# A change to a kernel

A Trainium2 kernel in raw Bass. Each change is traced through the code before it is run; then its result is given, and at the end why.

## The inputs

From the reference program:

~~~python
D_MODEL = 1024
BATCH = 1
SEQ = 512
DEPTH = 2
N_A = DEPTH // 2
N_B = DEPTH - N_A
GLA_HEADS = 4
GLA_QK = D_MODEL // 2
GLA_V = D_MODEL
GLA_HEAD_K = GLA_QK // GLA_HEADS
GLA_HEAD_V = GLA_V // GLA_HEADS
GATE_RANK = 16
GATE_TAU = 16.0
GLA_CHUNK = 64
GLA_IN = 2 * GLA_QK + 2 * GLA_V + GATE_RANK
SB_HEADS = 16
SB_HEAD_DIM = D_MODEL // SB_HEADS
BLOCK_Q = 128
D_FF = 4 * D_MODEL
DEEPNORM_ALPHA = (2.0 * DEPTH) ** 0.25
DEEPNORM_BETA = (8.0 * DEPTH) ** -0.25
LN_EPS = 1e-5
RMS_EPS = 1e-6
DEPTH_2 = 1
EPS = 1e-6
D_FF_2 = 4 * D_MODEL
M_HEADS = 4
M_DV = D_MODEL // 8
M_DQK = M_DV // 2
M_CONV = 5
M_CHUNK = 128
A_HEADS = 4
A_NOPE = D_MODEL // 8
A_ROPE = D_MODEL // 16
A_DV = D_MODEL // 8
A_DH = A_NOPE + A_ROPE
Q_LORA = D_MODEL // 4
KV_LORA = D_MODEL // 8
ROPE_THETA = 10000.0
Q_BLOCK = 128
M_QK_W = M_HEADS * M_DQK
M_V_W = M_HEADS * M_DV
N_GATES = 4 * M_HEADS
D_MIX = M_HEADS * M_DV + A_HEADS * A_DV
_drawn_inputs = setup_inputs
def setup_inputs(seed=0):
    out = dict(first_inputs(seed))
    for name, value in second_inputs(seed + 1).items():
        if name != "x":
            out[name + "_2"] = value
    return out
def setup_inputs(seed=0):
    import zlib
    import numpy as np
    out = dict(_drawn_inputs(seed))
    spreads = {}
    factors = {'gla_b_a': 5.54,
     'gla_norm_g': 8.0,
     'g_mix_norm_2': 4.28,
     'conv_b_2': 48.615,
     'g_mlstm_out_2': 37.822,
     'g_cq_2': 8.0,
     'g_ckv_2': 8.0,
     'g_q_2': 8.0,
     'g_k_2': 8.0,
     'g_ffn_norm_2': 9.321}
    for name, (base, spread) in spreads.items():
        noise = np.random.default_rng([zlib.crc32(name.encode()), seed]).standard_normal(out[name].shape)
        drawn = base * np.exp(spread * noise) if base else spread * noise
        out[name] = __import__('jax').numpy.asarray(drawn.astype(out[name].dtype))
    for name, factor in factors.items():
        out[name] = (out[name] * factor).astype(out[name].dtype)
    return out
~~~

## The kernel

This version passes the check below. Parts that the changes do not touch are left out, as marked.

~~~python
from contextlib import ExitStack
import numpy as np
import concourse.bass as bass
from concourse import mybir
F32 = mybir.dt.float32
F32R = mybir.dt.float32r
ALU = mybir.AluOpType
ACT = mybir.ActivationFunctionType
AX = mybir.AxisListType
P = 128
D = 1024
T = 512
C = D // P
TT = T // P
FFQ = 4
ALPHA = 4.0 ** 0.25
LN_EPS, RMS_EPS = 1e-5, 1e-6
GH = 4
GC = 64
SH = 16
MH = 4
AH = 4
RAW = 4
TWO_PI = 2 * np.pi
NEG = -1.0e30
ROUND = 12582912.0
_rest = TWO_PI - 6.28125
_mid = float(np.float16(_rest))
TWO_PI_PARTS = (6.28125, _mid, float(np.float32(_rest - _mid)))
MLP_BLOCKS = 2 * FFQ * C
B_GLA = 0
B_GLA_OUT = B_GLA + 25
B_MLP1 = B_GLA_OUT + C
B_SB = B_MLP1 + MLP_BLOCKS
B_SB_OUT = B_SB + 3 * C
B_MLP2 = B_SB_OUT + C
B_MIX = B_MLP2 + MLP_BLOCKS
B_MIX_OUT = B_MIX + 17
B_MLP3 = B_MIX_OUT + C
NB = B_MLP3 + MLP_BLOCKS
# ... lines 41 to 49 left out
NPAR = _n
NPAR1 = _cols["mixer's"][0]
TRI = [0, 512, 1024, 896]
class Steps:
    def __init__(self, semaphore, noted):
        self.semaphore, self.noted, self.count, self.seen = semaphore, noted, 0, set()
    def did(self, instruction, *name):
        instruction.then_inc(self.semaphore, 1)
        self.count += 1
        if name:
            assert name not in self.seen, name
            self.seen.add(name)
            self.noted[name] = self.count
    def __getitem__(self, name):
        name = name if isinstance(name, tuple) else (name,)
        if name not in self.noted and FINAL:
            raise KeyError(name)
        return self.noted.get(name, 1)
FINAL = []
def build(nc, counts, W, X, PAR, POS, Y, STOP=99):
    with ExitStack() as ctx:
        scopes = [ctx]
        def sb(name, shape, dt=F32):
            return scopes[-1].enter_context(nc.sbuf_tensor(name, shape, dt))
        def sem(name):
            return ctx.enter_context(nc.semaphore(name))
# ... lines 76 to 81 left out
        xh = sb("xh", [P, C, T], F32R)
        xl = sb("xl", [P, C, T], F32R)
# ... lines 84 to 161 left out
        banks = ctx.enter_context(nc.psum_tensor("banks", [P, 8, 512], F32))
        gb = [banks[:, k, :] for k in range(2)]
        def pc(name, a=0, b=None, rows=P):
            o, w = _cols[name]
            tile, o = (par, o) if o < NPAR1 else (par2, o - NPAR1)
            return tile[0:rows, o + a:o + (w if b is None else b)]
# ... lines 168 to 177 left out
        bank_free = [sem(f"bank_free{k}") for k in range(2)]
# ... lines 179 to 182 left out
        pe_step = sem("pe_step")
        act_step = sem("act_step")
        dve_step = sem("dve_step")
        PE = Steps(pe_step, counts[0])
        AS = Steps(act_step, counts[1])
        VS = Steps(dve_step, counts[2])
        NBX = B_SB if STOP == 1 else B_MIX if STOP == 2 else NB
        block = ctx.enter_context(nc.Block())
        def evacuated(eng, b):
            eng.wait_ge(bank_free[b % 2], b // 2 + 1)
        @block.sync
        def _(sp):
# ... lines 195 to 212 left out
        def _(pool):
            nc.gpsimd.memset(zero[:, :], 0.0).then_inc(zero_set, 1)
            pool.wait_ge(zero_set, 1)
            def split(b, r, k, first=False):
                pool.wait_ge(loaded[r], (b // RAW + 1) * 16 if isinstance(b, int) else (b - r) * (16 // RAW) + 16)
                if not first:
                    pool.wait_ge(block_done, b - 1)
                nc.gpsimd.tensor_tensor(
                    whi[k][:, :].rearrange("p (a b) -> p a b", b=T), raw[:, r, :].rearrange("p (a b) -> p a b", b=T),
                    zero[:, :].unsqueeze(1).broadcast_to([P, D // T, T]), ALU.add).then_inc(w_hi_done, 1)
                pool.wait_ge(w_hi_done, b + 1)
                nc.gpsimd.tensor_tensor(wlo[k][:, :], raw[:, r, :], whi[k][:, :].bitcast(F32),
                                        ALU.subtract).then_inc(w_ready, 1)
# ... lines 226 to 234 left out
        def _(pe):
            def product(b, k, free, hi, lo, chunk_ready=None, out=None):
                out = gb[k] if out is None else out
                pe.wait_ge(w_ready, b + 1)
                if free is not None:
                    pe.wait_ge(bank_free[k], free)
                for c in range(C):
                    if chunk_ready:
                        pe.wait_ge(dve_step, chunk_ready[c])
                    w = slice(c * P, c * P + P)
                    pe.matmul(out, whi[k][:, w], hi[:, c, :], start=(c == 0), stop=False)
                    pe.matmul(out, wlo[k][:, w], hi[:, c, :], start=False, stop=False)
                    m = pe.matmul(out, whi[k][:, w], lo[:, c, :], start=False, stop=(c == C - 1))
                m.then_inc(block_done, 1)
            def products(b0, n, hi=xh, lo=xl, chunk_ready=None):
                if n % 2:
                    product(b0, b0 % 2, b0 // 2 if b0 >= 2 else None, hi, lo, chunk_ready)
                    b0, n = b0 + 1, n - 1
                if b0 < 2:
                    for b in range(b0, b0 + 2):
                        product(b, b % 2, b // 2 if b >= 2 else None, hi, lo, chunk_ready)
                    b0, n = b0 + 2, n - 2
                with pe.Fori(0, n // 2) as i:
                    for j in range(2):
                        product(i * 2 + (b0 + j), (b0 + j) % 2, i + (b0 + j) // 2, hi, lo, chunk_ready)
            def mlp(b0, u0, chunk_ready):
                for q in range(FFQ):
                    products(b0, C, xh, xl, chunk_ready)
                    b0 += C
                    if q:
                        pe.wait_ge(hidden_ready, u0 + C * q)
                        products(b0, C, hh[(q - 1) % 2], hl[(q - 1) % 2])
                        b0 += C
                pe.wait_ge(hidden_ready, u0 + C * FFQ)
                products(b0, C, hh[(FFQ - 1) % 2], hl[(FFQ - 1) % 2])
            def norm_sums(name, parts):
                for k, part in enumerate(parts):
                    pe.wait_ge(dve_step, VS[name, "part", k])
                    PE.did(pe.matmul(banks[:, 2 + k, :], pc("ones"), part[:, :], start=True, stop=True),
                           name, "sum", k)
            def program(pe):
                products(B_GLA, 25, chunk_ready=[VS["x split", c] for c in range(C)])
                for t in range(TT):
                    for half in range(2):
                        n = 2 * t + half
                        evacuated(pe, B_GLA + 15)
                        evacuated(pe, B_GLA + 16)
                        if n >= 2:
                            pe.wait_ge(act_step, AS["v turned", n - 2])
                        for c in range(4):
                            m = pe.transpose(banks[:, 2 + n % 2, c * P:c * P + P],
                                             g_vT[:, 4 * half + c, t * P:t * P + P], pc("ident"))
                        PE.did(m, "v turned", n)
                for h in range(GH):
                    evacuated(pe, B_GLA)
                    pe.wait_ge(act_step, AS["v turned", 7])
                    if h:
                        pe.wait_ge(act_step, AS["z", h - 1])
# ... lines 293 to 295 left out
                    def turn_o(n):
                        pe.wait_ge(dve_step, VS["o normed", n])
                        if h and n == 4 * h:
                            pe.wait_ge(dve_step, VS["o gated", h - 1, 1])
                        for e in range(2):
                            m = pe.transpose(banks[:, e, (n % 4) * P:(n % 4) * P + P],
                                             g_on[:, n % 2, e * P:e * P + P], pc("ident"))
                        PE.did(m, "o turned", n)
                    for t in range(TT):
                        n = 4 * h + t
                        ts = slice(t * P, t * P + P)
                        pe.wait_ge(dve_step, VS["k end", h])
                        if n >= 1:
                            pe.wait_ge(dve_step, VS["att masked", n - 1])
                            pe.wait_ge(act_step, AS["k turned", n - 1])
                        PE.did(pe.matmul(banks[:, 3, 0:P], g_kd[:, ts], g_qd[:, ts], start=True, stop=True),
                               "att", n)
                        PE.did(pe.transpose(banks[:, 4, 0:P], g_ke[:, ts], pc("ident")), "k turned", n)
                        pe.wait_ge(act_step, AS["k turned", n])
                        if t == 0:
                            pe.wait_ge(act_step, AS["z", h])
# ... lines 317 to 319 left out
                        m = pe.matmul(banks[:, 7, 0:256], g_ket[0:64, n % 2, :], vs[0:64], start=True, stop=True)
                        if t < 3:
                            m = pe.matmul(banks[:, 2, 0:256], g_ket[64:P, n % 2, :], vs[64:P], start=True, stop=True)
                        PE.did(m, "u", n)
                        pe.wait_ge(dve_step, VS["att masked", n])
                        if n >= 2:
                            pe.wait_ge(dve_step, VS["o normed", n - 2])
                        o = banks[:, 5 + n % 2, 0:256]
                        PE.did(pe.matmul(o, g_att[:, n % 2, :], vs, start=True, stop=True, skip_group_check=True))
                        for k in range(2):
                            c = 2 * t + k
                            if c:
                                pe.wait_ge(dve_step, VS["S", h, c])
                                r = slice(64 * k, 64 * k + 64)
                                PE.did(pe.matmul(o[r], g_qd[:, t * P + 64 * k:t * P + 64 * k + 64], g_S[:, c % 2, :],
                                                 start=False, stop=True, skip_group_check=True), "inter", h, c)
                        if t:
                            turn_o(n - 1)
                    turn_o(4 * h + 3)
                pe.wait_ge(dve_step, VS["o gated", GH - 1, 1])
                products(B_GLA_OUT, C, chunk_ready=[VS["mix1 split", c] for c in range(C)])
                norm_sums("ln1", (s1, s2))
                mlp(B_MLP1, 0, [VS["ln1 split", c] for c in range(C)])
                norm_sums("ln2", (s1, s2))
                if STOP > 1:
                    Z = banks[:, 2:5, :].rearrange("p a b -> p (a b)")
                    R = banks[:, 5:8, :].rearrange("p a b -> p (a b)")
                    def project(c, parts):
                        for part in parts:
                            b = B_SB + 3 * c + part
                            pe.wait_ge(bank_free[(b - 1) % 2], (b - 1) // 2 + 1)
                            if part == 0 and c:
                                pe.wait_ge(act_step, AS["sv turned", c - 1])
                            product(b, b % 2, None, xh, xl,
                                    [VS["ln2 split", k] for k in range(C)] if c == 0 else None, gb[0])
                            if part == 2:
                                evacuated(pe, b)
                                for t in range(TT):
                                    m = pe.transpose(gb[0][:, t * P:t * P + P], t_vT[:, c % 2, t * P:t * P + P],
                                                     pc("ident"))
                                PE.did(m, "sv turned", c)
                    def scores(h):
                        r, c = slice(64 * (h % 2), 64 * (h % 2) + 64), h // 2
                        evacuated(pe, B_SB + 3 * c)
                        evacuated(pe, B_SB + 3 * c + 1)
                        if h:
                            pe.wait_ge(dve_step, VS["sb z", h - 1])
                        for i in range(TT):
                            m = pe.matmul(Z[:, TRI[i]:TRI[i] + T - i * P], t_k[r, c % 2, i * P:i * P + P],
                                          t_q[r, c % 2, i * P:T], start=True, stop=True, skip_group_check=True)
                        PE.did(m, "sb z", h)
                    def sums(h):
                        pe.wait_ge(dve_step, VS["sb sp", h])
                        for i in range(TT):
                            for j in range(i, TT):
                                for part, tile in enumerate((t_sh, t_sl)):
                                    m = pe.matmul(R[:, TRI[i] + (j - i) * P:TRI[i] + T - i * P],
                                                  t_one[:, 1 if j == i else 0, :],
                                                  tile[:, TRI[j]:TRI[j] + T - j * P],
                                                  start=(j == i and part == 0), stop=(j == TT - 1 and part == 1),
                                                  skip_group_check=True)
                        PE.did(m, "sb R", h)
                    def outputs(h):
                        r0, c = 64 * (h % 2), h // 2
                        pe.wait_ge(act_step, AS["sb w", h])
                        if h >= 2:
                            pe.wait_ge(dve_step, VS["sb split", c - 1])
                        for i in range(TT):
                            m = pe.matmul(gb[1][r0:r0 + 64, i * P:T], t_v[:, c % 2, i * P + r0:i * P + r0 + 64],
                                          t_e[:, h % 2, TRI[i]:TRI[i] + T - i * P], start=(i == 0), stop=(i == 3),
                                          skip_group_check=True)
                        PE.did(m, "sb o", h)
                    project(0, (0, 1, 2))
                    scores(0)
                    for h in range(SH):
                        c = h // 2 + 1
                        if c < C:
                            project(c, (2,) if h % 2 else (0, 1))
                        if h + 1 < SH:
                            scores(h + 1)
                        sums(h)
                        if h:
                            outputs(h - 1)
                    outputs(SH - 1)
                    pe.wait_ge(dve_step, VS["sb split", C - 1])
                    products(B_SB_OUT, C, t_oh, t_ol)
                    norm_sums("ln3", (s1, s2))
                    mlp(B_MLP2, 32, [VS["ln3 split", c] for c in range(C)])
                    norm_sums("ln4", (s1, s2))
                if STOP > 2:
                    norm_sums("rms1", (s2,))
                    products(B_MIX, 17, chunk_ready=[VS["rms1 split", c] for c in range(C)])
                    mixer_pe(pe)
                    products(B_MIX_OUT, C, chunk_ready=[VS["mix split", c] for c in range(C)])
                    norm_sums("rms2", (s2,))
                    mlp(B_MLP3, 64, [VS["rms2 split", c] for c in range(C)])
            def mixer_pe(pe):
                pe.wait_ge(par2_in, 16)
                evacuated(pe, B_MIX + 6)
                evacuated(pe, B_MIX + 7)
                for t in range(TT):
                    if t >= 2:
                        pe.wait_ge(act_step, AS["mv turned", t - 2])
                    for h in range(MH):
                        m = pe.transpose(banks[:, 2 + t % 2, h * P:h * P + P], m_vT[:, h, t * P:t * P + P], pc("ident"))
                    PE.did(m, "mv turned", t)
                pe.wait_ge(act_step, AS["mv turned", 3])
                for k, (name, tile) in enumerate((("ml G", m_I), ("ml e", m_u))):
                    pe.wait_ge(*((dve_step, VS["ml G"]) if k == 0 else (act_step, AS["ml e"])))
                    for t in range(TT):
                        m = pe.transpose(banks[:, 2 + k, t * 64:t * 64 + 64], tile[:, t * P:t * P + P],
                                         pc("ident", 0, 64, rows=64))
                    PE.did(m, name)
                pe.wait_ge(dve_step, VS["ml cols"])
                pe.wait_ge(dve_step, VS["ml qk", 3])
                Z = banks[:, 2:5, :].rearrange("p a b -> p (a b)")
                for h in range(MH):
# ... lines 437 to 460 left out
                    for t in range(TT):
                        pe.wait_ge(dve_step, VS["ml hn", h])
                        m = pe.transpose(banks[:, 0, t * P:t * P + P], m_hn[:, t, :], pc("ident"))
                    PE.did(m, "ml hT", h)
                pe.wait_ge(dve_step, VS["la sq"])
# ... lines 466 to 499 left out
                    def turn_p(t):
                        n = 4 * h + t
                        pe.wait_ge(dve_step, VS["la p", n])
                        if n >= 2:
                            pe.wait_ge(act_step, AS["la pT", n - 2])
                        for i in range(TT):
                            m = pe.transpose(banks[:, n % 2, i * P:i * P + P], a_p[:, n % 2, i * P:i * P + P],
                                             pc("ident"))
                        PE.did(m, "la pT", n)
# ... lines 509 to 528 left out
        def _(act):
            def last():
                act.wait_ge(act_step, AS.count)
            def bank(b):
                act.wait_ge(block_done, b + 1)
                return gb[b % 2]
            def mlp(b0, u0):
                for q in range(FFQ):
                    b = b0 + (2 * q - 1 if q else 0) * C
                    u = u0 + C * q
                    with act.Fori(0, C // 2) as i:
                        for j in range(2):
                            act.wait_ge(up_squared, i * 2 + (u + j + 1))
                            act.wait_ge(block_done, i * 2 + (b + j + 1))
                            nc.scalar.activation(relu[:, j, :], gb[(b + j) % 2], ACT.Relu).then_inc(relu_done, 1)
            def squares(name, b0=None, normed=None):
                for c in range(C):
                    if b0 is None:
                        act.wait_ge(act_step, AS[normed, "out", c])
                    else:
                        evacuated(act, b0 + c)
                    if c >= 2:
                        act.wait_ge(dve_step, VS[name, "sq added", c - 2])
                    AS.did(nc.scalar.activation(sq[:, c % 2, :], res[:, c, :], ACT.Square), name, "sq", c)
            def norm(name, g, b, eps, center, split):
                act.wait_ge(dve_step, VS[name, "var"])
                AS.did(nc.scalar.activation(rstd[:, :], tmp2[:, 0, :], ACT.Ln, bias=pc(eps)))
                last()
                AS.did(nc.scalar.activation(rstd[:, :], rstd[:, :], ACT.Exp, scale=-0.5), name, "rstd")
                for c in range(C):
                    act.wait_ge(dve_step, VS[name, "scaled", c])
                    if center:
                        AS.did(nc.scalar.activation(res[:, c, :], tmp[:, c % 2, :], ACT.Identity,
                                                    scale=pc(g[0], g[1] + c, g[1] + c + 1),
                                                    bias=pc(b[0], b[1] + c, b[1] + c + 1)), name, "out", c)
                        if split:
                            last()
                            AS.did(nc.scalar.activation(xh[:, c, :], res[:, c, :], ACT.Copy), name, "hi", c)
                    else:
                        AS.did(nc.scalar.activation(tmp2[:, c % 2, :], tmp[:, c % 2, :], ACT.Copy,
                                                    scale=pc(g[0], g[1] + c, g[1] + c + 1)), name, "out", c)
                        last()
                        AS.did(nc.scalar.activation(xh[:, c, :], tmp2[:, c % 2, :], ACT.Copy), name, "hi", c)
            def mixer_act(act):
                act.dma_start(par2[:, :], PAR[:, NPAR1:NPAR]).then_inc(par2_in, 16)
                for t in range(TT):
                    act.wait_ge(pe_step, PE["mv turned", t])
                    AS.did(nc.scalar.activation(m_v[:, t, :, 0:P], banks[:, 2 + t % 2, :].rearrange(
                        "p (h n) -> p h n", n=P), ACT.Copy), "mv turned", t)
# ... lines 578 to 593 left out
                for h in range(MH):
                    for d in range(2):
# ... lines 596 to 598 left out
                        for i in range(TT):
                            G = m_Gc[:, i, 32 * d + h:32 * d + h + 1]
# ... lines 601 to 643 left out
                for h in range(AH):
                    for side in range(2):
# ... lines 646 to 655 left out
                        last()
                        AS.did(nc.scalar.activation(rstd[:, :], rstd[:, :], ACT.Exp, scale=-0.5), "la nrstd", h, side)
                    for t in range(TT):
                        n = 4 * h + t
# ... lines 660 to 662 left out
                        AS.did(nc.scalar.activation(a_p[:, n % 2, :], banks[:, 6 + n % 2, :], ACT.Exp,
                                                    scale=192 ** -0.5, bias=m_dn[:, n % 2:n % 2 + 1],
                                                    accum_out=m_ss[:, n % 2:n % 2 + 1]), "la e", n)
                        last()
                        AS.did(nc.scalar.activation(m_ss[:, 3:4], m_ss[:, n % 2:n % 2 + 1], ACT.Copy), "la l", n)
                        act.wait_ge(pe_step, PE["la pT", n])
                        if h and t == 0:
                            act.wait_ge(pe_step, PE["la out", h - 1])
                        AS.did(nc.scalar.activation(a_pT[:, :, t * P:t * P + P], banks[:, n % 2, :].rearrange(
                            "p (i t) -> p i t", t=P), ACT.Copy), "la pT", n)
            act.wait_ge(par_in, 16)
            for c in range(C):
                act.wait_ge(x_in[c], 16)
                AS.did(nc.scalar.activation(xh[:, c, :], res[:, c, :], ACT.Copy), "x hi", c)
            b = bank(0)
            nc.scalar.activation(g_a1[:, :], b[0:16, :], ACT.Copy).then_inc(bank_free[0], 1)
            for c in range(C):
                evacuated(act, B_GLA + 17 + c)
                if c >= 2:
                    act.wait_ge(dve_step, VS["g silu", c - 2])
                AS.did(nc.scalar.activation(tmp[:, c % 2, :], g_g[:, c, :], ACT.Sigmoid), "g sig", c)
            for n in range(8):
                act.wait_ge(pe_step, PE["v turned", n])
                AS.did(nc.scalar.activation(g_v[:, n // 2, (n % 2) * 512:(n % 2) * 512 + 512], banks[:, 2 + n % 2, :],
                                            ACT.Copy), "v turned", n)
            for h in range(GH):
                act.wait_ge(pe_step, PE["gate", h])
# ... lines 690 to 692 left out
                last()
                AS.did(nc.scalar.activation(g_e[:, :], g_ab[:, :], ACT.Exp, scale=-1.0))
                last()
                AS.did(nc.scalar.activation(g_e[:, :], g_e[:, :], ACT.Ln, bias=pc("one", 0, 1)), "l", h)
                act.wait_ge(dve_step, VS["to end", h])
                bl = g_b[:, :].rearrange("p (n c) -> p n c", c=GC)[:, :, GC - 1]
                AS.did(nc.scalar.activation(tmp[:, 0, :], g_b[:, :], ACT.Exp, scale=1 / 16.0), "eb", h)
                AS.did(nc.scalar.activation(tmp[:, 1, :], g_b[:, :], ACT.Exp, scale=-1 / 16.0), "enb", h)
                AS.did(nc.scalar.activation(tmp2[:, 1, :], tmp2[:, 0, :], ACT.Exp, scale=1 / 16.0), "ee", h)
                if h:
                    act.wait_ge(dve_step, VS["S", h - 1, 7])
                AS.did(nc.scalar.activation(g_dec[:, :], bl, ACT.Exp, scale=1 / 16.0), "dec", h)
                for t in range(TT):
                    n = 4 * h + t
                    act.wait_ge(pe_step, PE["k turned", n])
                    AS.did(nc.scalar.activation(g_ket[:, n % 2, :], banks[:, 4, 0:P], ACT.Copy),
                           "k turned", n)
                    act.wait_ge(pe_step, PE["inter", h, 2 * t + 1])
                    o = banks[:, 5 + n % 2, 0:256]
                    if n >= 2:
                        act.wait_ge(dve_step, VS["o normed", n - 2])
                    AS.did(nc.scalar.activation(g_junk[:, :], o, ACT.Square, accum_out=g_ss[:, 2 * (n % 2):2 * (n % 2) + 1]))
                    last()
                    s = g_ss[:, 2 * (n % 2):2 * (n % 2) + 1]
                    d = g_ss[:, 2 * (n % 2) + 1:2 * (n % 2) + 2]
                    AS.did(nc.scalar.activation(d, s, ACT.Ln, scale=1 / 256.0, bias=pc("rms_eps")))
                    last()
                    AS.did(nc.scalar.activation(d, d, ACT.Exp, scale=-0.5), "o rstd", n)
            squares("ln1", B_GLA_OUT)
            norm("ln1", ("ln", 0), ("ln", 8), "ln_eps", True, True)
            mlp(B_MLP1, 0)
            squares("ln2", B_MLP1 + 7 * C)
            norm("ln2", ("ln", 16), ("ln", 24), "ln_eps", True, STOP > 1)
            if STOP > 1:
                AS.did(nc.scalar.activation(t_one[:, 0, :], pc("one"), ACT.Copy))
                AS.did(nc.scalar.activation(t_one[:, 1, :], pc("tri"), ACT.Copy), "ones split")
                def v_turned(c):
                    act.wait_ge(pe_step, PE["sv turned", c])
                    if c >= 2:
                        act.wait_ge(pe_step, PE["sb o", 2 * c - 3])
                    AS.did(nc.scalar.activation(t_v[:, c % 2, :], gb[0], ACT.Copy), "sv turned", c)
                def softplus(h):
                    e = t_e[:, h % 2, :]
                    act.wait_ge(dve_step, VS["sb m", h])
                    AS.did(nc.scalar.activation(e, e, ACT.Exp))
                    last()
                    AS.did(nc.scalar.activation(e, e, ACT.Ln, bias=pc("one", 0, 1)), "sb l", h)
                v_turned(0)
                softplus(0)
                for h in range(SH):
                    if h + 1 < SH:
                        softplus(h + 1)
                    if h % 2 and h // 2 + 1 < C:
                        v_turned(h // 2 + 1)
                    act.wait_ge(dve_step, VS["sb lw", h])
                    AS.did(nc.scalar.activation(t_e[:, h % 2, :], t_sp[:, h % 2, :], ACT.Exp), "sb w", h)
                squares("ln3", B_SB_OUT)
                norm("ln3", ("ln", 32), ("ln", 40), "ln_eps", True, True)
                mlp(B_MLP2, 32)
                squares("ln4", B_MLP2 + 7 * C)
                norm("ln4", ("ln", 48), ("ln", 56), "ln_eps", True, False)
            if STOP > 2:
                squares("rms1", normed="ln4")
                norm("rms1", ("gmix", 0), None, "rms_eps", False, True)
                mixer_act(act)
                squares("rms2", B_MIX_OUT)
                norm("rms2", ("gffn", 0), None, "rms_eps", False, True)
                mlp(B_MLP3, 64)
        @block.vector
        def _(dve):
            def last():
                dve.wait_ge(dve_step, VS.count)
            def take(dst, b, scale=1.0, bank=None):
                dve.wait_ge(block_done, b + 1)
                nc.vector.tensor_scalar(dst, gb[b % 2] if bank is None else bank, scale, None, ALU.mult).then_inc(bank_free[b % 2], 1)
            def add_residual(name, b0, alpha, sums):
                for c in range(C):
                    b = b0 + c
                    dve.wait_ge(block_done, b + 1)
                    nc.vector.scalar_tensor_tensor(out=res[:, c, :], in0=res[:, c, :], scalar=alpha, in1=gb[b % 2],
                                                   op0=ALU.mult, op1=ALU.add).then_inc(bank_free[b % 2], 1)
                    evacuated(dve, b)
                    if sums:
                        add_sums(name, c, sums)
            def add_sums(name, c, sums):
                if sums == 2:
                    if c == 0:
                        VS.did(nc.vector.tensor_copy(s1[:, :], res[:, c, :]))
                    else:
                        last()
                        VS.did(nc.vector.tensor_tensor(s1[:, :], s1[:, :], res[:, c, :], ALU.add),
                               *((name, "part", 0) if c == C - 1 else ()))
                dve.wait_ge(act_step, AS[name, "sq", c])
                if c == 0:
# ... lines 787 to 790 left out
                if c == C - 1:
                    last()
                    VS.did(nc.vector.tensor_copy(sq[0:1, 0, 0:2], s2[0:1, 0:2]), name, "part", 1 if sums == 2 else 0)
            def norm(name, center, split):
                if center:
                    dve.wait_ge(pe_step, PE[name, "sum", 0])
                    VS.did(nc.vector.tensor_copy(mean[:, :], banks[:, 2, :]))
                    last()
                    VS.did(nc.vector.tensor_tensor(tmp2[:, 1, :], mean[:, :], mean[:, :], ALU.mult))
                    last()
                    dve.wait_ge(pe_step, PE[name, "sum", 1])
                    VS.did(nc.vector.tensor_tensor(tmp2[:, 0, :], banks[:, 3, :], tmp2[:, 1, :], ALU.subtract))
                    last()
                    VS.did(nc.vector.tensor_scalar(tmp2[:, 0, :], tmp2[:, 0, :], 0.0, None, ALU.max), name, "var")
                else:
                    dve.wait_ge(pe_step, PE[name, "sum", 0])
                    VS.did(nc.vector.tensor_copy(tmp2[:, 0, :], banks[:, 2, :]), name, "var")
                def low(c):
                    dve.wait_ge(act_step, AS[name, "hi", c])
                    src = res[:, c, :] if center else tmp2[:, c % 2, :]
                    VS.did(nc.vector.tensor_tensor(xl[:, c, :], src, xh[:, c, :].bitcast(F32), ALU.subtract),
                           name + " split", c)
                dve.wait_ge(act_step, AS[name, "rstd"])
                for c in range(C):
                    if c >= 2:
                        dve.wait_ge(act_step, AS[name, "out", c - 2])
                    if center:
                        VS.did(nc.vector.tensor_tensor(tmp[:, c % 2, :], res[:, c, :], mean[:, :], ALU.subtract))
                        last()
                        VS.did(nc.vector.tensor_tensor(tmp[:, c % 2, :], tmp[:, c % 2, :], rstd[:, :], ALU.mult),
                               name, "scaled", c)
                    else:
                        VS.did(nc.vector.tensor_tensor(tmp[:, c % 2, :], res[:, c, :], rstd[:, :], ALU.mult),
                               name, "scaled", c)
                    if split and c:
                        low(c - 1)
                if split:
                    low(C - 1)
            def split_pair(c):
                dve.wait_ge(pe_step, PE["sb o", 2 * c + 1])
                VS.did(nc.vector.tensor_copy(t_oh[:, c, :], gb[1]))
                last()
                VS.did(nc.vector.tensor_tensor(t_ol[:, c, :], gb[1], t_oh[:, c, :].bitcast(F32), ALU.subtract),
                       "sb split", c)
            def mlp(b0, u0, alpha, name, sums):
                def down(b, first):
                    with dve.Fori(0, C // 2) as i:
                        for j in range(2):
                            dve.wait_ge(block_done, i * 2 + (b + j + 1))
                            r = res[:, bass.ds(i * 2 + j, 1), :].rearrange("p a t -> p (a t)")
                            nc.vector.scalar_tensor_tensor(
                                out=r, in0=r, scalar=alpha if first else 1.0, in1=gb[(b + j) % 2],
                                op0=ALU.mult, op1=ALU.add).then_inc(bank_free[(b + j) % 2], 1)
                for q in range(FFQ):
                    b = b0 + (2 * q - 1 if q else 0) * C
                    u = u0 + C * q
                    with dve.Fori(0, C // 2) as i:
                        for j in range(2):
                            dve.wait_ge(relu_done, i * 2 + (u + j + 1))
                            nc.vector.scalar_tensor_tensor(out=tmp2[:, j, :], in0=gb[(b + j) % 2], scalar=0.0,
                                                           in1=relu[:, j, :], op0=ALU.max,
                                                           op1=ALU.mult).then_inc(bank_free[(b + j) % 2], 1)
                            dve.wait_ge(bank_free[(b + j) % 2], i + ((b + j) // 2 + 1))
                            h = hh[q % 2][:, bass.ds(i * 2 + j, 1), :].rearrange("p a t -> p (a t)")
                            l = hl[q % 2][:, bass.ds(i * 2 + j, 1), :].rearrange("p a t -> p (a t)")
                            nc.vector.tensor_scalar(h, tmp2[:, j, :], 1.0, None, ALU.mult).then_inc(up_squared, 1)
                            dve.wait_ge(up_squared, i * 2 + (u + j + 3))
                            nc.vector.tensor_tensor(l, tmp2[:, j, :], h.bitcast(F32),
                                                    ALU.subtract).then_inc(hidden_ready, 1)
                    if q:
                        down(b + C, q == 1)
                add_residual(name, b0 + 7 * C, 1.0, sums)
            def split_out(c, src):
                last()
                VS.did(nc.vector.tensor_scalar(xh[:, c, :], src, 1.0, None, ALU.mult))
                last()
                VS.did(nc.vector.tensor_tensor(xl[:, c, :], src, xh[:, c, :].bitcast(F32), ALU.subtract),
                       "mix split", c)
            def mixer_dve(dve):
# ... lines 870 to 880 left out
                nc.vector.tensor_copy(m_kpe[:, :], banks[0:64, (B_MIX + 15) % 2, :])\
                    .then_inc(bank_free[(B_MIX + 15) % 2], 1)
                k = (B_MIX + 16) % 2
                dve.wait_ge(block_done, B_MIX + 17)
                VS.did(nc.vector.tensor_copy(m_F[:, :], banks[0:64, k, :]))
                nc.vector.tensor_copy(m_I[:, :], banks[64:P, k, :]).then_inc(bank_free[k], 1)
                last()
                VS.did(nc.vector.tensor_scalar(m_F[:, :], m_F[:, :], pc("bf", rows=64), None, ALU.add), "ml F")
# ... lines 889 to 928 left out
                Z = banks[:, 2:5, :].rearrange("p a b -> p (a b)")[:, 0:1280]
# ... lines 930 to 1030 left out
            for c in range(C):
                dve.wait_ge(act_step, AS["x hi", c])
                VS.did(nc.vector.tensor_tensor(xl[:, c, :], res[:, c, :], xh[:, c, :].bitcast(F32), ALU.subtract),
                       "x split", c)
            for c in range(8):
                take(g_qk[:, c, :], B_GLA + 1 + c)
            for c in range(C):
                take(g_vT[:, c, :], B_GLA + 9 + c)
            for c in range(C):
                take(g_g[:, c, :], B_GLA + 17 + c)
                if c:
                    dve.wait_ge(act_step, AS["g sig", c - 1])
# ... lines 1043 to 1047 left out
            for h in range(GH):
# ... lines 1049 to 1065 left out
                for t in range(TT):
# ... lines 1067 to 1088 left out
                                                                  scalar=g_dec[:, c:c + 1], in1=u, op0=ALU.mult,
                                                                  op1=ALU.add), "S", h, c + 1)
                    VS.noted[("state", n)] = VS.count
                    dve.wait_ge(act_step, AS["o rstd", n])
                    if n >= 2:
                        dve.wait_ge(pe_step, PE["o turned", n - 2])
                    VS.did(nc.vector.tensor_scalar(g_on[:, n % 2, :], banks[:, 5 + n % 2, 0:256],
                                                   g_ss[:, 2 * (n % 2) + 1:2 * (n % 2) + 2], None, ALU.mult),
                           "o normed", n)
                dve.wait_ge(pe_step, PE["o turned", 4 * h + 3])
                for e in range(2):
                    c = 2 * h + e
                    VS.did(nc.vector.scalar_tensor_tensor(out=tmp2[:, e, :], in0=banks[:, e, :],
                                                          scalar=pc("normg", e, e + 1), in1=g_g[:, c, :],
                                                          op0=ALU.mult, op1=ALU.mult), "o gated", h, e)
                    last()
                    VS.did(nc.vector.tensor_scalar(xh[:, c, :], tmp2[:, e, :], 1.0, None, ALU.mult))
                    last()
                    VS.did(nc.vector.tensor_tensor(xl[:, c, :], tmp2[:, e, :], xh[:, c, :].bitcast(F32),
                                                   ALU.subtract), "mix1 split", c)
            add_residual("ln1", B_GLA_OUT, ALPHA, 2)
            norm("ln1", True, True)
            mlp(B_MLP1, 0, ALPHA, "ln2", 2)
            norm("ln2", True, STOP > 1)
            if STOP > 1:
                Z = banks[:, 2:5, :].rearrange("p a b -> p (a b)")[:, 0:1280]
                R = banks[:, 5:8, :].rearrange("p a b -> p (a b)")[:, 0:1280]
                def take_pair(c, parts):
                    for part in parts:
                        if c >= 2:
                            dve.wait_ge(pe_step, PE["sb o" if part == 2 else "sb z", 2 * c - 3])
                        take((t_q, t_k, t_vT)[part][:, c % 2, :], B_SB + 3 * c + part, 0.125 if part == 0 else 1.0,
                             gb[0])
                def take_scores(h):
                    dve.wait_ge(pe_step, PE["sb z", h])
                    VS.did(nc.vector.tensor_copy(t_z[:, h % 2, :], Z), "sb z", h)
                    last()
                    if h >= 2:
                        dve.wait_ge(pe_step, PE["sb o", h - 2])
                    VS.did(nc.vector.tensor_scalar(t_e[:, h % 2, :], t_z[:, h % 2, :], 40.0, None, ALU.min),
                           "sb m", h)
                def diagonal(tile, mask, op):
                    d = tile.rearrange("p (a b) -> p a b", b=256)[:, 0:5:2, 0:P]
                    VS.did(nc.vector.tensor_tensor(d, d, pc(mask).unsqueeze(1).broadcast_to([P, 3, P]), op))
                    return nc.vector.tensor_tensor(tile[:, 896:1024], tile[:, 896:1024], pc(mask), op)
                def softplus(h):
                    sp = t_sp[:, h % 2, :]
                    dve.wait_ge(act_step, AS["sb l", h])
                    VS.did(nc.vector.tensor_tensor(sp, t_z[:, h % 2, :], t_e[:, h % 2, :], ALU.max))
                    last()
                    VS.did(diagonal(sp, "strict", ALU.mult))
                    last()
                    VS.did(nc.vector.tensor_scalar(t_sh[:, :], sp, 1.0, None, ALU.mult))
                    last()
                    VS.did(nc.vector.tensor_tensor(t_sl[:, :], sp, t_sh[:, :].bitcast(F32), ALU.subtract),
                           "sb sp", h)
                take_pair(0, (0, 1, 2))
                take_scores(0)
                dve.wait_ge(act_step, AS["ones split"])
                for h in range(SH):
                    softplus(h)
                    c = h // 2 + 1
                    if c < C:
                        take_pair(c, (2,) if h % 2 else (0, 1))
                    if h + 1 < SH:
                        take_scores(h + 1)
                    sp = t_sp[:, h % 2, :]
                    dve.wait_ge(pe_step, PE["sb R", h])
                    VS.did(nc.vector.tensor_tensor(sp, t_z[:, h % 2, :], R, ALU.subtract))
                    last()
                    VS.did(diagonal(sp, "neg_sb", ALU.add), "sb lw", h)
                    if h % 2 == 0 and h:
                        split_pair(h // 2 - 1)
                split_pair(C - 1)
                add_residual("ln3", B_SB_OUT, ALPHA, 2)
                norm("ln3", True, True)
                mlp(B_MLP2, 32, ALPHA, "ln4", 2)
                norm("ln4", True, False)
            if STOP > 2:
                for c in range(C):
                    dve.wait_ge(act_step, AS["ln4", "out", c])
                    add_sums("rms1", c, 1)
                norm("rms1", False, True)
                mixer_dve(dve)
                add_residual("rms2", B_MIX_OUT, 1.0, 1)
                norm("rms2", False, True)
                mlp(B_MLP3, 64, 1.0, "last", 0)
            for c in range(C if STOP > 2 else 0):
                VS.did(nc.vector.tensor_copy(tmp2[0:1, 0, c:c + 1], res[0:1, c, 0:1]), "out", c)
            if STOP == 1:
                for c in range(C):
                    dve.wait_ge(act_step, AS["ln2", "out", c])
                    VS.did(nc.vector.tensor_copy(tmp2[0:1, 0, c:c + 1], res[0:1, c, 0:1]), "out", c)
            if STOP == 2:
# ... lines 1183 to 1185 left out
def blocks(w):
    w = np.asarray(w)
    n = w.shape[1] // P
    return w.reshape(C, P, n, P).transpose(2, 1, 0, 3).reshape(n, P, D)
def placed(w, at):
    w = np.asarray(w)
    out = np.zeros((D, P), w.dtype)
    out[:, at] = w
    return blocks(out)
def mlp_stream(up, down):
    up, down = blocks(up), [blocks(np.asarray(down)[q * D:q * D + D]) for q in range(FFQ)]
    parts = [up[0:C]]
    for q in range(1, FFQ):
        parts += [up[q * C:q * C + C], down[q - 1]]
    return np.concatenate(parts + [down[FFQ - 1]])
def chunked(v, rows=P):
    return np.asarray(v).reshape(-1, rows).T
def _dram(**inp):
# ... lines 1204 to 1214 left out
    W = np.ascontiguousarray(np.concatenate(stream))
    par = np.zeros((P, NPAR), np.float32)
    def put(name, a, row=0):
        o, w = _cols[name]
        a = np.asarray(a)
        par[row:row + a.shape[0], o:o + a.shape[1]] = a
# ... lines 1221 to 1270 left out
STOP_AT = 99
def kernel(**inputs):
# ... lines 1273 to 1277 left out
    for second in range(2):
# ... lines 1279 to 1281 left out
        aps = [nc.dram_tensor(n, a.shape, mybir.dt.from_np(a.dtype), kind="ExternalInput").ap()
               for n, a in (("w_stream", W), ("x_t", x), ("params", par), ("pos", pos))]
        y = nc.dram_tensor("y_t", (C, P, T), F32, kind="ExternalOutput").ap()
# ... lines 1285 to 1288 left out
~~~

## The check

Each version is built for the chip and then run in the instruction-level simulator with its race detector on. The run must end, and the outputs must be finite and agree with the reference within bounds. A version can fail by a data race, a semaphore race, a deadlock, NaN or inf, wrong values, a read of memory that it has not written, or a refusal by the build. The simulator fills memory that was never written with NaN and refuses most reads of bytes that still belong to an earlier tile.

## Change 1, to the kernel above

~~~diff
--- before.py
+++ after.py
@@ -344,20 +344,18 @@
                 if STOP > 1:
                     Z = banks[:, 2:5, :].rearrange("p a b -> p (a b)")
                     R = banks[:, 5:8, :].rearrange("p a b -> p (a b)")
-                    def project(c, parts):
-                        for part in parts:
-                            b = B_SB + 3 * c + part
-                            pe.wait_ge(bank_free[(b - 1) % 2], (b - 1) // 2 + 1)
-                            if part == 0 and c:
-                                pe.wait_ge(act_step, AS["sv turned", c - 1])
-                            product(b, b % 2, None, xh, xl,
-                                    [VS["ln2 split", k] for k in range(C)] if c == 0 else None, gb[0])
-                            if part == 2:
-                                evacuated(pe, b)
-                                for t in range(TT):
-                                    m = pe.transpose(gb[0][:, t * P:t * P + P], t_vT[:, c % 2, t * P:t * P + P],
-                                                     pc("ident"))
-                                PE.did(m, "sv turned", c)
+                    def project(c, part):
+                        b = B_SB + 3 * c + part
+                        evacuated(pe, b - 1)
+                        if part == 0 and c:
+                            pe.wait_ge(act_step, AS["sv turned", c - 1])
+                        product(b, b % 2, None, xh, xl,
+                                [VS["ln2 split", k] for k in range(C)] if c == 0 else None, gb[0])
+                    def turn_v(c):
+                        evacuated(pe, B_SB + 3 * c + 2)
+                        for t in range(TT):
+                            m = pe.transpose(gb[0][:, t * P:t * P + P], t_vT[:, c % 2, t * P:t * P + P], pc("ident"))
+                        PE.did(m, "sv turned", c)
                     def scores(h):
                         r, c = slice(64 * (h % 2), 64 * (h % 2) + 64), h // 2
                         evacuated(pe, B_SB + 3 * c)
@@ -389,17 +387,24 @@
                                           t_e[:, h % 2, TRI[i]:TRI[i] + T - i * P], start=(i == 0), stop=(i == 3),
                                           skip_group_check=True)
                         PE.did(m, "sb o", h)
-                    project(0, (0, 1, 2))
+                    for part in range(3):
+                        project(0, part)
+                    turn_v(0)
                     scores(0)
                     for h in range(SH):
                         c = h // 2 + 1
-                        if c < C:
-                            project(c, (2,) if h % 2 else (0, 1))
                         if h + 1 < SH:
                             scores(h + 1)
-                        sums(h)
                         if h:
                             outputs(h - 1)
+                        if c < C:
+                            project(c, 2 if h % 2 else 0)
+                        sums(h)
+                        if c < C:
+                            if h % 2:
+                                turn_v(c)
+                            else:
+                                project(c, 1)
                     outputs(SH - 1)
                     pe.wait_ge(dve_step, VS["sb split", C - 1])
                     products(B_SB_OUT, C, t_oh, t_ol)
@@ -737,15 +742,30 @@
                     AS.did(nc.scalar.activation(e, e, ACT.Exp))
                     last()
                     AS.did(nc.scalar.activation(e, e, ACT.Ln, bias=pc("one", 0, 1)), "sb l", h)
+                def take_pair(c, part):
+                    b = B_SB + 3 * c + part
+                    if c >= 2:
+                        act.wait_ge(pe_step, PE[("sv turned", c - 2) if part == 2 else ("sb z", 2 * c - 3)])
+                    bank(b)
+                    nc.scalar.activation((t_q, t_k, t_vT)[part][:, c % 2, :], gb[0], ACT.Copy,
+                                         scale=0.125 if part == 0 else 1.0).then_inc(bank_free[b % 2], 1)
+                for part in range(3):
+                    take_pair(0, part)
                 v_turned(0)
                 softplus(0)
                 for h in range(SH):
+                    c = h // 2 + 1
                     if h + 1 < SH:
                         softplus(h + 1)
-                    if h % 2 and h // 2 + 1 < C:
-                        v_turned(h // 2 + 1)
+                    if c < C:
+                        take_pair(c, 2 if h % 2 else 0)
                     act.wait_ge(dve_step, VS["sb lw", h])
                     AS.did(nc.scalar.activation(t_e[:, h % 2, :], t_sp[:, h % 2, :], ACT.Exp), "sb w", h)
+                    if c < C:
+                        if h % 2:
+                            v_turned(c)
+                        else:
+                            take_pair(c, 1)
                 squares("ln3", B_SB_OUT)
                 norm("ln3", ("ln", 32), ("ln", 40), "ln_eps", True, True)
                 mlp(B_MLP2, 32)
@@ -1113,12 +1133,6 @@
             if STOP > 1:
                 Z = banks[:, 2:5, :].rearrange("p a b -> p (a b)")[:, 0:1280]
                 R = banks[:, 5:8, :].rearrange("p a b -> p (a b)")[:, 0:1280]
-                def take_pair(c, parts):
-                    for part in parts:
-                        if c >= 2:
-                            dve.wait_ge(pe_step, PE["sb o" if part == 2 else "sb z", 2 * c - 3])
-                        take((t_q, t_k, t_vT)[part][:, c % 2, :], B_SB + 3 * c + part, 0.125 if part == 0 else 1.0,
-                             gb[0])
                 def take_scores(h):
                     dve.wait_ge(pe_step, PE["sb z", h])
                     VS.did(nc.vector.tensor_copy(t_z[:, h % 2, :], Z), "sb z", h)
@@ -1134,24 +1148,25 @@
                 def softplus(h):
                     sp = t_sp[:, h % 2, :]
                     dve.wait_ge(act_step, AS["sb l", h])
+                    if h >= 2:
+                        dve.wait_ge(act_step, AS["sb w", h - 2])
                     VS.did(nc.vector.tensor_tensor(sp, t_z[:, h % 2, :], t_e[:, h % 2, :], ALU.max))
                     last()
                     VS.did(diagonal(sp, "strict", ALU.mult))
                     last()
+                    if h:
+                        dve.wait_ge(pe_step, PE["sb R", h - 1])
                     VS.did(nc.vector.tensor_scalar(t_sh[:, :], sp, 1.0, None, ALU.mult))
                     last()
                     VS.did(nc.vector.tensor_tensor(t_sl[:, :], sp, t_sh[:, :].bitcast(F32), ALU.subtract),
                            "sb sp", h)
-                take_pair(0, (0, 1, 2))
                 take_scores(0)
                 dve.wait_ge(act_step, AS["ones split"])
+                softplus(0)
                 for h in range(SH):
-                    softplus(h)
-                    c = h // 2 + 1
-                    if c < C:
-                        take_pair(c, (2,) if h % 2 else (0, 1))
                     if h + 1 < SH:
                         take_scores(h + 1)
+                        softplus(h + 1)
                     sp = t_sp[:, h % 2, :]
                     dve.wait_ge(pe_step, PE["sb R", h])
                     VS.did(nc.vector.tensor_tensor(sp, t_z[:, h % 2, :], R, ALU.subtract))
~~~

### Trace

1. Hunks in order.
 - PE `project` takes one part and waits `evacuated(pe, b - 1)`. The transposes become `turn_v(c)`. Both use bank 0 (`gb[0]`) and `t_vT`.
 - The PE loop order becomes scores(h+1), outputs(h-1), project, sums(h), then turn_v or project(c,1).
 - `take_pair` moves to ACT. It reads `gb[0]`, writes `t_q`, `t_k`, `t_vT`, and increments `bank_free[b % 2]`.
 - The ACT loop is reordered around it.
 - DVE loses `take_pair`.
 - DVE `softplus` gains waits on "sb w" h-2 and "sb R" h-1, and runs one head ahead of the R subtraction.

2. Block numbers. B_GLA_OUT = 25, B_MLP1 = 33, B_SB = 33 + 64 = 97, and B_SB_OUT = 121. Pair c uses blocks 97+3c to 99+3c.
 - project(0,0), b = 97, waits bank_free[0] >= 49, which is block 96 (96//2+1 = 49).
 - b = 98 waits bank_free[1] >= 49, block 97. b = 99 waits bank_free[0] >= 50, block 98.
 - `evacuated` expands to the same expression that was written out before.

3. Can increments of bank_free from DVE and ACT mix?
 - DVE's last increments before this phase are for blocks 95 and 96.
 - ACT's first, for block 97, follows `bank(b)` (block_done >= 98). Product 97 waits for evacuated(96) and the "ln2 split" values, which DVE reaches after both blocks: `add_residual` ends each block with `evacuated(dve, b)`.
 - At the far end, block 120 is ACT's last (bank_free[0] = 61). Product 121 waits bank_free[1] >= 121//2 = 60, which is block 119; product 122 waits bank_free[0] >= 61, which is block 120.
 - DVE increments only after those products. The two sources never overlap.

4. Bank 0 between uses.
 - turn_v(c) overwrites it after `evacuated(pe, B_SB + 3 * c + 2)`, so ACT's read into `t_vT` is complete, and that same increment publishes `t_vT`.
 - project(c,0) waits AS["sv turned", c-1], so `v_turned` has read the transposes.
 - After the loop, product 122 reuses bank 0. turn_v(7) and v_turned(7) occur at h = 13, and outputs(15) waits "sb w" 15, later on ACT than v_turned(7).

5. Operand reuse.
 - `t_q` and `t_k`, slot c%2, were last read by scores(2c-3); ACT waits PE["sb z", 2c-3]. For c = 2 that is head 1, the last head of pair 0.
 - `t_vT` was last read by turn_v(c-2), and ACT waits PE["sv turned", c-2]. This replaces the old "sb o" wait with the direct reader.
 - `t_v` keeps its wait on "sb o" 2c-3.
 - scores(h) still waits evacuated for parts 0 and 1 of its pair, now an ACT completion. For h = 2 these are blocks 100 and 101, both projected in trip 0.

6. Operand legality. ACT reads fp32 PSUM and writes SBUF with `ACT.Copy` and an immediate scale. ACTIVATE computes func(scale * in + bias), so 0.125 is applied as it was by the old multiply. The declarations of `t_q`, `t_k`, `t_vT` are left out; `ACT.Copy` already writes the F32R `xh`, and with a scale writes `tmp2`.

7. Main suspicion: does sums(h+1) overwrite R before DVE has read R of head h?
 - Formerly "sb sp" h+1 came after the subtraction of head h. Now DVE runs softplus(h+1) first, then `t_z[:, h % 2, :], R, ALU.subtract`. Thus `pe.wait_ge(dve_step, VS["sb sp", h])` no longer protects banks 5 to 7.
 - PE trip h+1 is scores(h+2), outputs(h), project, sums(h+1). outputs(h) executes `pe.wait_ge(act_step, AS["sb w", h])`.
 - ACT's "sb w" h follows VS["sb lw", h], issued after a `last()` on the subtraction.
 - At trip 1, outputs(0) precedes sums(1); at trip 15, outputs(14) precedes sums(15). The moved `outputs` closes it.

8. Single buffers `t_sh` and `t_sl`. softplus(h+1) writes them after PE["sb R", h], the last matmul of sums(h). The first call has no earlier reader. That new wait is exact.

9. `t_sp`, `t_z`, `t_e` with the shifted order.
 - softplus(h+1) writes t_sp[(h+1)%2], last read by ACT's exponential of head h-1. The new wait on AS["sb w", h-1] covers it, and through "sb lw" the diagonal writes as well.
 - take_scores(h+1) writes t_z[(h+1)%2], last read by the subtraction of head h-1. The `last()` before the `neg_sb` diagonal waited for that.
 - The subtraction of head h overwrites t_sp[h%2]; its last reader was the t_sl operation of softplus(h), and several `last()` waits lie between.
 - t_e[(h+1)%2] waits PE["sb o", h-1], as before. ACT's final write to t_e[h%2] waits "sb lw" h, past DVE's maximum.

10. Does a cycle arise? First trip:
 - DVE does take_scores(0), softplus(0), take_scores(1). PE scores(1) waits only VS["sb z",0].
 - ACT does softplus(1) after "sb m" 1, then take_pair(1,0) after block 100, which PE issues before sums(0).
 - sums(0) needs "sb sp" 0, already produced. DVE softplus(1) then gets "sb R" 0 and goes on to "sb lw" 0. PE project(1,1) needs ACT's take of block 100, which precedes ACT's wait on "sb lw" 0.

 Trip 1:
 - scores(2) needs blocks 100 and 101. ACT takes 101 after "sb w" 0 and before softplus(2).
 - outputs(0) needs "sb w" 0. project(1,2) needs block 101 taken. ACT softplus(2) needs "sb m" 2, which needs scores(2) and outputs(0). ACT then takes block 102, which turn_v(1) wants after sums(1). sums(1) needs "sb sp" 1 from trip 0.

 Middle trip 4:
 - outputs(3) needs "sb w" 3 and split 0, from DVE trip 2. project(3,0) needs block 105 taken and "sv turned" 2, both in ACT trip 3.
 - DVE's split_pair(1) at the end of trip 4 waits "sb o" 3, already issued.

 Last: trips 14 and 15 project nothing. outputs(14) needs split 6, made in DVE trip 14 after "sb o" 13. outputs(15) needs "sb w" 15 and split 6, and split_pair(7) follows it. No wait points to a later instruction in a closed ring.

11. Other banks. scores(h+1) writes banks 2 to 4 after VS["sb z", h]. outputs writes bank 1 after the split of the previous pair. DVE and ACT no longer share bank 0 here. First writes to `t_q` by ACT come after block_done 98, which orders them behind earlier PE products and behind DVE's "ln2 split" work. The allocation lines are left out, but those waits cover plausible earlier occupants.

12. Names. PE[("sv turned", c-2)] and PE[("sb z", 2c-3)] are recorded by `PE.did`. AS["sb w", h-2] and PE["sb R", h-1] exist for every index used, and no name is recorded twice.

13. Weighing. The riskiest new access is PE's write of R in sums(h+1) against DVE's delayed read of head h; the "sb w" wait in outputs(h), now ahead of sums(h+1), closes it. Buffer reuse, bank 0, semaphore counts and the wait chain also close. The forecast is that the version passes, with a small remainder for the unseen allocations.

Verdict before the run: it passes the check (chance of passing: 90 in 100).

### Result

The version passed the check.

## Why change 1 passed

A near version deadlocked:

~~~text
DeadlockException: Deadlock detected!
simulate(): machine quiescent with 41 timeline(s) still parked — deadlock:
  core 0 I-1718: parked on SemWait { wait: SyncWait { sync_type: semaphore, id: 120, ant_name: Some("bank_free0"), wait_mode: sem_ge_imm, wait_value: Some(52), wait_reg: None }, receive_overhead_ns: 29 }
  core 0 I-171: parked on SemWait { wait: SyncWait { sync_type: semaphore, id: 119, ant_name: Some("block_done"), wait_mode: sem_ge_reg, wait_value: None, wait_reg: Some("Pool_Pool___fori_151_i_snap_154") }, receive_overhead_ns: 35 }
[cut]
~~~

From that version to this one:

~~~diff
--- before.py
+++ after.py
@@ -396,4 +396,6 @@
                         if h + 1 < SH:
                             scores(h + 1)
+                        if h:
+                            outputs(h - 1)
                         if c < C:
                             project(c, 2 if h % 2 else 0)
@@ -404,6 +406,4 @@
                             else:
                                 project(c, 1)
-                        if h:
-                            outputs(h - 1)
                     outputs(SH - 1)
                     pe.wait_ge(dve_step, VS["sb split", C - 1])
~~~

The easiest place to break was where PE issues `outputs(h - 1)`. DVE's `take_scores(h)` waits `PE["sb o", h - 2]` for h >= 2, and ACT's `softplus(h)` needs "sb m" h from it. ACT issues `softplus(2)` before `take_pair(1, 2)`, which frees block 102.

The near version issued `outputs(0)` at the end of trip 1, after `turn_v(1)`. PE waited there for block 102 (97+3+2), bank_free[0] >= 102//2+1 = 52, the message's value; I-1718 is likely that wait. ACT was held in `softplus(2)` for "sb m" 2, DVE in `take_scores(2)` for "sb o" 0, and "sb o" 0 lay behind PE's wait. The Pool wait on `block_done` is likely a consequence.

Here `outputs(h - 1)` stands before `project` and `turn_v`. `outputs(0)` needs only "sb w" 0, which ACT issues before `softplus(2)`, so the ring is open. The rule comes from the code: a semaphore wait holds every later instruction in its engine's program.

The same line keeps R safe. `outputs(h)` waits `AS["sb w", h]` before `sums(h+1)`, so DVE's delayed subtraction of head h has finished. In trips 14 and 15, where nothing is projected, only the waits in `outputs` do this: "sb w" 13 alone in trip 14, and in trip 15 "sb w" 14 and also "sb split" 6, which DVE issues after that subtraction. The near order would have left R exposed there (not run).

On a chip. No chip run of this version is shown, and a pass in the simulator leaves that open.

The trace in hindsight. The forecast was right. Step 10 decided it: its trip 1 says "sb m" 2 "needs scores(2) and outputs(0)" and that ACT "then takes block 102, which turn_v(1) wants after sums(1)". Those are the edges of the near version's ring, seen open in this order. Step 7 closed the other real risk, R, by the "sb w" wait in `outputs(h)`.

One detail of step 1 is false: only `turn_v` uses `t_vT`, while `project` writes `gb[0]` alone. Step 10's "waits only" for scores(1) leaves out its waits for blocks 97 and 98, which `scores(0)` had already met. Neither bears on the verdict.

Step 6 on the declarations of `t_q`, `t_k` and `t_vT`, and step 11 on earlier occupants of their memory, rested on left-out lines. The pass settles both for the simulator, as it does the mixing of DVE and ACT increments on `bank_free` in step 3.

To carry over. When PSUM evacuation moves to another engine and one head's work is issued earlier, follow each wait across all the engines' program orders for the first trips. Check also the last trips, where the projection's waits drop out and a single wait must still protect a shared bank.
